# A change to a kernel

A Trainium2 kernel in Tile for eight cores. Each change is traced through the code before it is run; then its result is given, and at the end why.

## The inputs

From the reference program:

~~~python
D_MODEL = 1024
BATCH = 1
SEQ = 1024
DEPTH = 1
GRID_W = 64
N_HEADS_A = 8
HEAD_DIM = 64
W_ATTN = N_HEADS_A * HEAD_DIM
WIN_H = 8
WIN_W = 16
N_BLOCKS_B = 8
BLOCK_W = 64
W_LRU = N_BLOCKS_B * BLOCK_W
CONV_W = 4
C_LRU = 8.0
SPLITS = (W_ATTN, W_ATTN, W_ATTN, W_ATTN, W_LRU, W_LRU, D_MODEL, D_MODEL)
D_IN = sum(SPLITS)
ALPHA = (2 * DEPTH) ** 0.25
BETA = (8 * DEPTH) ** -0.25
LN_EPS = 1e-5
kernel_name = "hybrid_natten_rglru_deepnorm_encoder"
_drawn_inputs = setup_float32
def setup_float32(seed: int = 0) -> dict:
    key = jax.random.key(0)
    ks = jax.random.split(key, 16)
    f32 = jnp.float32
    D = D_MODEL
    x = jax.random.normal(ks[0], (BATCH, SEQ, D), f32)
    emb_ln_g = 1.0 + 0.01 * jax.random.normal(ks[1], (D,), f32)
    emb_ln_b = 0.01 * jax.random.normal(ks[2], (D,), f32)
    w_in = jax.random.normal(ks[3], (DEPTH, D, D_IN), f32) * D ** -0.5
    rpb = 0.1 * jax.random.normal(ks[4], (DEPTH, N_HEADS_A, 2 * WIN_H - 1, 2 * WIN_W - 1), f32)
    conv_w = jax.random.normal(ks[5], (DEPTH, CONV_W, W_LRU), f32) * CONV_W ** -0.5
    conv_b = 0.01 * jax.random.normal(ks[6], (DEPTH, W_LRU), f32)
    lru_gate_w = jax.random.normal(ks[7], (DEPTH, 2, 2, N_BLOCKS_B, BLOCK_W, BLOCK_W), f32) * BLOCK_W ** -0.5
    lru_gate_b = 0.01 * jax.random.normal(ks[8], (DEPTH, 2, 2, N_BLOCKS_B, BLOCK_W), f32)
    a_c = jax.random.uniform(ks[9], (DEPTH, 2, W_LRU), f32, 0.9, 0.999)
    a_base = a_c ** (1.0 / C_LRU)
    lru_lambda = jnp.log(a_base) - jnp.log1p(-a_base)
    w_branch_attn = jax.random.normal(ks[10], (DEPTH, W_ATTN, D), f32) * (W_ATTN ** -0.5) * BETA
    w_branch_lru = jax.random.normal(ks[11], (DEPTH, W_LRU, D), f32) * (W_LRU ** -0.5) * BETA
    b_merge = 0.01 * jax.random.normal(ks[12], (DEPTH, 2, D), f32)
    w_out = jax.random.normal(ks[13], (DEPTH, D, D), f32) * (D ** -0.5) * BETA
    ln_g = 1.0 + 0.01 * jax.random.normal(ks[14], (DEPTH, D), f32)
    ln_b = 0.01 * jax.random.normal(ks[15], (DEPTH, D), f32)
    return {"x": x, "emb_ln_g": emb_ln_g, "emb_ln_b": emb_ln_b, "w_in": w_in, "rpb": rpb,
            "conv_w": conv_w, "conv_b": conv_b, "lru_gate_w": lru_gate_w, "lru_gate_b": lru_gate_b,
            "lru_lambda": lru_lambda, "w_branch_attn": w_branch_attn, "w_branch_lru": w_branch_lru,
            "b_merge": b_merge, "w_out": w_out, "ln_g": ln_g, "ln_b": ln_b}
def setup_float32(seed=0):
    import zlib
    import numpy as np
    out = dict(_drawn_inputs(seed))
    spreads = {}
    factors = {'emb_ln_g': 5.257,
     'emb_ln_b': 4.091,
     'rpb': 8.0,
     'conv_b': 5.943,
     'lru_gate_b': 64.0,
     'w_branch_attn': 3.997,
     'b_merge': 35.963,
     'ln_g': 33.115,
     'ln_b': 32.956}
    for name, (base, spread) in spreads.items():
        noise = np.random.default_rng([zlib.crc32(name.encode()), seed]).standard_normal(out[name].shape)
        drawn = base * np.exp(spread * noise) if base else spread * noise
        out[name] = __import__('jax').numpy.asarray(drawn.astype(out[name].dtype))
    for name, factor in factors.items():
        out[name] = (out[name] * factor).astype(out[name].dtype)
    return out
def setup_inputs():
    return {k: jnp.asarray(v).astype(jnp.bfloat16) for k, v in setup_float32(0).items()}
~~~

## The kernel

This version passes the check below.

~~~python
import contextlib
import math
import ml_dtypes
import numpy as np
import concourse.bass as bass
import concourse.tile as tile
from concourse import mybir
from concourse.replica_groups import get_cc_xor_peer_info
F32 = mybir.dt.float32
BF = mybir.dt.bfloat16
ACT = mybir.ActivationFunctionType
OP = mybir.AluOpType
AX = mybir.AxisListType
ALPHA = 2.0 ** 0.25
EPS = 1e-5
BIG = -(2.0 ** 20)
S8 = ("core_a", "core_b", "hbm")
GROUPS = [list(range(8))]
def input_shard_spec():
    return {
        "rpb": (None, S8, None, None),
        "conv_w": (None, None, S8),
        "conv_b": (None, S8),
        "lru_gate_w": (None, None, None, S8, None, None),
        "lru_gate_b": (None, None, None, S8, None),
        "lru_lambda": (None, None, S8),
    }
def _mask_tables():
    rows, cols = 16, 64
    rs = np.clip(np.arange(rows) - 4, 0, 8)
    cs = np.clip(np.arange(cols) - 8, 0, 48)
    q = np.zeros((64, rows, cols), np.float32)
    k = np.zeros((64, rows, cols), np.float32)
    for a in range(9):
        q[a] = (rs == a)[:, None]
        kr = np.arange(rows)
        k[a] = np.where((kr >= a) & (kr < a + 8), 0.0, BIG)[:, None]
    for a in range(49):
        q[9 + a] = (cs == a)[None, :]
        kc = np.arange(cols)
        k[9 + a] = np.where((kc >= a) & (kc < a + 16), 0.0, BIG)[None, :]
    q = q.reshape(64, 2, 8, 4, 16)[:, :, ::-1, :, ::-1].transpose(0, 1, 3, 2, 4)
    return np.ascontiguousarray(q.reshape(64, 1024)).astype(ml_dtypes.bfloat16), k.reshape(64, 1024).astype(ml_dtypes.bfloat16)
def _route(arm, r, xor):
    p = get_cc_xor_peer_info(arm.logical, xor)
    return r ^ xor, p.peer_pid, p.peer_routing_id, p.peer_dma_mask
def _split_masks(routes):
    far = [i for i, t in enumerate(routes) if t[3] != 0xFFFF]
    near = [i for i, t in enumerate(routes) if t[3] == 0xFFFF]
    used = 0
    masks = [0] * len(routes)
    for i in far + near:
        n = 0
        for e in range(16):
            if n < 2 and (routes[i][3] >> e) & 1 and not (used >> e) & 1:
                masks[i] |= 1 << e
                used |= 1 << e
                n += 1
        assert n == 2
    return masks
def _ap(t, offset, dims):
    return bass.AP(t, offset, dims)
def kernel(tc, ins, outs):
    nc = tc.nc
    out = outs[0]
    x = ins["x"]
    w_in = ins["w_in"]
    ET = mybir.EngineType
    def hd(a):
        return a.tensor if isinstance(a, bass.AP) else a
    qm_np, km_np = _mask_tables()
    bf = ml_dtypes.bfloat16
    ident_d = nc.inline_tensor(np.eye(128).astype(bf), name="ident_c")
    qm_d = nc.inline_tensor(qm_np, name="qmask_c")
    km_d = nc.inline_tensor(km_np, name="kmask_c")
    sel = np.zeros((128, 2, 128), np.float32)
    sel[4:6, 0] = 1.0
    sel[64:128, 1, 0:64] = np.eye(64)
    sel_d = nc.inline_tensor(sel.reshape(128, 256).astype(bf), name="sel_c")
    pid = {}
    with contextlib.ExitStack() as es:
        cp = es.enter_context(tc.sbuf_pool(name="const", bufs=1))
        wk = es.enter_context(tc.sbuf_pool(name="work", bufs=2))
        wk4 = es.enter_context(tc.sbuf_pool(name="work4", bufs=4))
        pm = es.enter_context(tc.psum_pool(name="pmm", bufs=4))
        pt = es.enter_context(tc.psum_pool(name="ptr", bufs=3))
        pv = es.enter_context(tc.psum_pool(name="ppv", bufs=1))
        dp = es.enter_context(tc.tile_pool(name="dram", bufs=1, space=bass.MemoryType.DRAM))
        es.enter_context(tc.manual_schedule(engines={ET.PE, ET.Activation, ET.SP, ET.DVE}))
        def T(name, shape, dt=BF):
            return cp.tile(shape, dt, name=name)
        xall = T("xall", [128, 8, 1024])
        wr = T("wr", [128, 3, 8, 128])
        BASES = [2560, 2048, 512, 1024, 0, 1536]
        ident2 = T("ident2", [128, 128])
        ident = ident2[:, :]
        vecs = T("vecs", [32, 128])
        selt = T("selt", [128, 2, 128])
        def xload(t0, n):
            nc.sync.dma_start(xall[:, t0:t0 + n, :], x[0, t0 * 128:(t0 + n) * 128, :].rearrange("(i p) f -> p i f", p=128))
        def wslice(j):
            nc.sync.dma_start(wr[:, j // 2, :, 64 * (j % 2):64 * (j % 2) + 64], w_in[0].rearrange("(k p) c -> p k c", p=128)[:, :, bass.ds(pid["sp"] * 64 + BASES[j], 64)])
        xo = T("xo", [128, 1024])
        PAD = 160
        rpad = dp.tile([1, PAD * 2 + 465], BF, name="rpad")
        rph = ins["rpb"][0, 0].rearrange("a b -> (a b)").unsqueeze(0)
        rt = rpad[:, :]
        nc.sync.dma_start(ident2[:], ident_d[:, :])
        xload(0, 2)
        nc.sync.dma_start(vecs[0:8, :], ins["emb_ln_g"][:].rearrange("(k p) -> k p", p=128))
        nc.sync.dma_start(vecs[8:16, :], ins["emb_ln_b"][:].rearrange("(k p) -> k p", p=128))
        nc.sync.dma_start(vecs[16:32, :], ins["b_merge"][0].rearrange("t (k p) -> (t k) p", p=128))
        xload(2, 2)
        pid["sp"] = nc.sync.partition_id()
        for j in range(2):
            wslice(j)
        nc.sync.dma_start(xo[:], x[0, bass.ds(pid["sp"] * 128, 128), :])
        for j in range(2, 4):
            wslice(j)
        nc.sync.dma_start(selt[:], sel_d[:, :].rearrange("p (a b) -> p a b", a=2))
        for t in (4, 6):
            xload(t, 2)
        for j in range(4, 6):
            wslice(j)
        nc.sync.dma_start(rpad[:, PAD:PAD + 465], rph)
        nc.sync.dma_start(_ap(rt.tensor, rt.offset + 0, [[PAD + 465, 2], [1, PAD]]), _ap(rph.tensor, rph.offset, [[0, 2], [1, PAD]]))
        nc.scalar.preload_act_table_set("natural_log_exp_and_others")
        warm = T("warm", [128, 512])
        nc.vector.memset(warm[:], 0.0)
        epsc = T("epsc", [128, 4], F32)
        for c, val in enumerate((EPS, EPS / (ALPHA * ALPHA), 1e-30, math.log(0.5))):
            nc.vector.memset(epsc[:, c:c + 1], val)
        u2 = T("u2", [128, 1027])
        nc.gpsimd.memset(u2[:, 0:2], 0.0)
        nc.gpsimd.memset(u2[:, 1024:1027], 0.0)
        gw = T("gw", [128, 2, 128])
        nc.gpsimd.memset(gw[:], 0.0)
        bz = T("bz", [128, 8, 2])
        cw = T("cw", [128, 4])
        for d in range(2):
            nc.gpsimd.dma_start(cw[64 * d:64 * d + 64], _ap(hd(ins["conv_w"]), 0, [[1, 64], [64, 4]]), allow_slow_non_contiguous=True)
        lam = T("lam", [128, 1])
        nc.gpsimd.dma_start(lam[:], ins["lru_lambda"][0].rearrange("a c -> (a c)").unsqueeze(1))
        cb = T("cb", [128, 1])
        nc.gpsimd.dma_start(cb[:], _ap(hd(ins["conv_b"]), 0, [[0, 2], [1, 64], [1, 1]]), allow_slow_non_contiguous=True)
        gb = T("gb", [128, 2])
        qT = T("qT", [128, 1024])
        kT = T("kT", [128, 1024])
        def warmup(n):
            ps = pm.tile([128, 512], F32, name="mm")
            for _ in range(n):
                nc.tensor.matmul(ps[:], warm[:, 0:128], warm[:], start=True, stop=True)
        warmup(10)
        vT = T("vT", [128, 32], F32)
        vB = T("vB", [128, 16])
        hb = T("hb", [128, 16], F32)
        def vec_prep():
            vps = pm.tile([128, 32], BF, name="mm")
            nc.tensor.transpose(vps[:], vecs[:], ident[0:32, 0:32])
            nc.vector.tensor_copy(vB[:], vps[:, 0:16])
            nc.vector.tensor_copy(bz[:], vps[:, 0:16].rearrange("p (a k) -> p k a", a=2))
            nc.vector.tensor_copy(vT[:], vps[:])
            nc.vector.tensor_scalar(hb[:], vps[:, 16:32], 0.5, None, OP.mult)
        wrow = T("wrow", [128, 3, 128])
        wcol = T("wcol", [128, 3, 128])
        nc.gpsimd.memset(wcol[:], 0.0)
        def sums(cs):
            c0, n = cs[0], len(cs)
            ps = pm.tile([128, n, 2], F32, name="mm")
            for c in cs:
                for k in range(8):
                    nc.tensor.matmul(ps[:, c - c0, :], wr[:, c, k, :], bz[:, k, :], start=(k == 0), stop=(k == 7))
            cs_ = slice(c0, c0 + n)
            nc.vector.tensor_scalar(wcol[:, cs_, 0:2], ps[:, :, 0:1].broadcast_to([128, n, 2]), -1.0, None, OP.mult)
            nc.vector.scalar_tensor_tensor(wcol[:, cs_, 2:3], ps[:, :, 0:1], -1.0, wcol[:, cs_, 0:1], OP.mult, OP.subtract)
            nc.vector.tensor_copy(wcol[:, cs_, 3:4], ps[:, :, 1:2])
        stp = {}
        def sums_t_mm(cs):
            stp[cs[0]] = pm.tile([128, len(cs), 128], BF, name="mm")
            for c in cs:
                nc.tensor.transpose(stp[cs[0]][:, c - cs[0], :], wcol[:, c, :], ident)
        def sums_t_ev(cs):
            nc.vector.tensor_copy(wrow[:, cs[0]:cs[0] + len(cs), :], stp[cs[0]][:])
        xT = T("xT", [128, 8, 1024])
        mvs = T("mvs", [128, 2], F32)
        rstd = T("rstd", [128, 1], F32)
        cols = T("cols", [128, 128])
        rowo = T("rowo", [32, 128])
        rows6 = T("rows6", [128, 1024])
        nc.gpsimd.memset(cols[:], 0.0)
        nc.gpsimd.memset(rows6[32:64, :], 0.0)
        nc.gpsimd.memset(rows6[64:128, :], 0.0)
        rsb = T("rsb", [128, 1024], F32)
        def stats_a():
            st = wk.tile([128, 2, 6], F32, name="st")
            for c in range(2):
                nc.vector.bn_stats(st[:, c, :], xo[:, c * 512:(c + 1) * 512])
            nc.vector.bn_aggr(mvs[:], st[:].rearrange("p a b -> p (a b)"))
            lv = wk.tile([128, 1], F32, name="lv")
            nc.scalar.activation(lv[:], mvs[:, 1:2], ACT.Ln, bias=epsc[:, 0:1])
            nc.scalar.activation(rstd[:], lv[:], ACT.Exp, scale=-0.5)
            nc.scalar.activation(cols[:, 3:4], lv[:], ACT.Exp, scale=0.5)
            nc.vector.tensor_copy(cols[:, 0:3:2], mvs[:, 0:1].broadcast_to([128, 2]))
            nc.vector.tensor_tensor(cols[:, 1:2], mvs[:, 0:1], cols[:, 0:1], OP.subtract)
        def stats_b():
            nc.vector.tensor_copy(cols[:, 4:5], rstd[:])
            nc.vector.tensor_tensor(cols[:, 5:6], rstd[:], cols[:, 4:5], OP.subtract)
            nc.vector.scalar_tensor_tensor(mvs[:, 1:2], mvs[:, 0:1], -1.0, rstd[:], OP.mult, OP.mult)
        def stats_send():
            ps = pm.tile([128, 128], BF, name="mm")
            nc.tensor.transpose(ps[:], cols[:], ident)
            nc.vector.tensor_copy(rowo[:], ps[0:32, :])
            with tc.collective(replica_groups=GROUPS, shared_outs=[rows6[0:32, :]], sems=1) as cc:
                (recv,) = cc.sems
                for arm in tc.SwitchCoreId([ET.Pool], n=128):
                    r = arm.logical % 8
                    routes = [_route(arm, r, xr) for xr in range(8)]
                    masks = _split_masks(routes)
                    cc.remote_dma_fused([
                        bass.RemoteDMATransfer(dma_engine_mask=m, src=rowo[:],
                                               dst=bass.Dst(rows6[0:32, r * 128:(r + 1) * 128], rid=rid, pnc=pnc, write_sem=recv.sem))
                        for (dst, pnc, rid, _), m in zip(routes, masks)])
                cc.wait_inc(recv, 16, acquire=[rows6[0:32, :]])
        ho = T("ho", [128, 8, 128])
        xn = T("xn", [128, 1024])
        def own_norm():
            nc.vector.tensor_scalar(xn[:], xo[:], rstd[:], mvs[:, 1:2], OP.mult, OP.add)
        def own_tr():
            tp = pm.tile([128, 8, 128], BF, name="mm")
            for k in range(8):
                nc.tensor.transpose(tp[:, k, :], xn[:, k * 128:(k + 1) * 128], ident)
            return tp
        def own_ev(tp, ks):
            for k in ks:
                nc.vector.tensor_scalar(ho[:, k, :], tp[:, k, :], vT[:, k:k + 1], vT[:, 8 + k:9 + k], OP.mult, OP.add)
        rbp = {}
        def row_bc_mm(hf):
            rbp[hf] = pm.tile([128, 512], F32, name="mm")
            nc.tensor.matmul(rbp[hf][:], selt[:, 0, :], rows6[:, HS[hf]], start=True, stop=True)
        def row_bc_ev(hf):
            nc.scalar.activation(rsb[:, HS[hf]], rbp[hf][:], ACT.Copy)
        HS = [slice(0, 512), slice(512, 1024)]
        def tr_tiles():
            return [pt.tile([128, 2, 512], BF, name="tr") for _ in range(3)] + [pv.tile([128, 2, 512], BF, name="pv")]
        def tr_mm(trs, hf, kk, pr):
            for k2 in range(2):
                k = 2 * kk + k2
                for i in (2 * pr, 2 * pr + 1):
                    nc.tensor.transpose(trs[kk][:, k2, i * 128:(i + 1) * 128], xall[:, 4 * hf + i, k * 128:(k + 1) * 128], ident)
        def tr_ev(trs, hf, k, act):
            tr = trs[k // 2]
            if act:
                nc.scalar.activation(xT[:, k, HS[hf]], tr[:, k % 2, :], ACT.Copy, scale=vT[:, k:k + 1])
            else:
                nc.vector.tensor_scalar(xT[:, k, HS[hf]], tr[:, k % 2, :], vT[:, k:k + 1], None, OP.mult)
        def proj(hf, c, ps=None, ks=range(8)):
            if ps is None:
                ps = pm.tile([128, 512], F32, name="mm")
            for k in ks:
                nc.tensor.matmul(ps[:], wr[:, c, k, :], xT[:, k, HS[hf]], start=(k == 0), stop=False)
            return ps
        def proj_end(ps, hf, c):
            nc.tensor.matmul(ps[:], wrow[:, c, :], rows6[:, HS[hf]], start=False, stop=True)
        K0 = [0, 8, 24, 32]
        zb = T("zb", [64, 1024])
        szb = T("szb", [64, 1024])
        za = T("za", [128, 1024])
        sza = T("sza", [128, 1024])
        vN = T("vN", [128, 1024])
        vTt = T("vTt", [128, 4, 16, 32])
        def ev_u2(ps, hf):
            sl = HS[hf]
            nc.vector.tensor_tensor(u2[0:64, 2 + hf * 512:2 + hf * 512 + 512], ps[64:128, :], rsb[64:128, sl], OP.mult)
            nc.scalar.activation(u2[64:128, 1 + hf * 512:1 + hf * 512 + 512], u2[0:64, 2 + hf * 512:2 + hf * 512 + 512], ACT.Copy)
        def ev_zb(ps, hf):
            sl = HS[hf]
            nc.vector.tensor_tensor(zb[:, sl], ps[0:64, :], rsb[0:64, sl], OP.mult)
            nc.scalar.activation(szb[:, sl], zb[:, sl], ACT.Tanh, scale=0.5)
            nc.gpsimd.tensor_tensor(szb[:, sl], szb[:, sl], zb[:, sl], OP.mult)
            nc.gpsimd.tensor_tensor(szb[:, sl], szb[:, sl], zb[:, sl], OP.add)
        def ev_k(ps, hf):
            sl = HS[hf]
            nc.vector.scalar_tensor_tensor(kT[0:64, sl], ps[0:64, :], 0.125, rsb[0:64, sl], OP.mult, OP.mult)
        def ev_v(ps, hf):
            sl = HS[hf]
            nc.vector.scalar_tensor_tensor(vN[64:128, sl], ps[64:128, :], 0.25 / ALPHA, rsb[64:128, sl], OP.mult, OP.mult)
            vn3 = vN[:, :].rearrange("p (r c) -> p r c", c=64)
            for g in range(4):
                nc.gpsimd.tensor_copy(vTt[64:128, g, 8 * hf:8 * hf + 8, :], vn3[64:128, 8 * hf:8 * hf + 8, K0[g]:K0[g] + 32])
        def ev_q(ps, hf):
            sl = HS[hf]
            src = ps[0:64, :].rearrange("p (r g c) -> p r g c", g=4, c=16)[:, ::-1, :, ::-1]
            rsv = rsb[0:64, sl].rearrange("p (r g c) -> p r g c", g=4, c=16)[:, ::-1, :, ::-1]
            dst = qT[0:64, sl].rearrange("p (g r c) -> p r g c", g=4, c=16)
            nc.vector.tensor_tensor(dst, src, rsv, OP.mult)
        def ev_za(ps, hf):
            sl = HS[hf]
            nc.vector.tensor_tensor(za[64:128, sl], ps[64:128, :], rsb[64:128, sl], OP.mult)
        def silu_a(hf):
            sl = HS[hf]
            nc.scalar.activation(sza[64:128, sl], za[64:128, sl], ACT.Tanh, scale=0.5)
        def silu_m(hf):
            sl = HS[hf]
            nc.gpsimd.tensor_tensor(sza[64:128, sl], sza[64:128, sl], za[64:128, sl], OP.mult)
            nc.gpsimd.tensor_tensor(sza[64:128, sl], sza[64:128, sl], za[64:128, sl], OP.add)
        lsm = T("lsm", [128, 6], F32)
        gbh = T("gbh", [128, 2], F32)
        cbf = T("cbf", [128, 1], F32)
        dg = T("dg", [128, 2, 2, 64])
        def lru_consts_act():
            nc.scalar.activation(lsm[:, 0:1], lam[:], ACT.Abs)
            nc.scalar.activation(lsm[:, 1:2], lsm[:, 0:1], ACT.Exp, scale=-1.0)
            nc.scalar.activation(lsm[:, 2:3], lsm[:, 1:2], ACT.Ln, bias=1.0)
        def lru_consts():
            nc.vector.tensor_scalar(lsm[:, 3:4], lam[:], -1.0, 0.0, OP.mult, OP.max)
            nc.vector.tensor_tensor(lsm[:, 3:4], lsm[:, 3:4], lsm[:, 2:3], OP.add)
            nc.vector.tensor_scalar(lsm[:, 4:5], lsm[:, 3:4], -4.0, None, OP.mult)
            nc.vector.tensor_scalar(lsm[:, 5:6], lsm[:, 3:4], 4.0, None, OP.mult)
            nc.vector.tensor_scalar(gbh[:], gb[:], 0.5, None, OP.mult)
            nc.vector.tensor_copy(cbf[:], cb[:])
            for d in range(2):
                bc = [64, 2, 2, 64]
                nc.gpsimd.tensor_tensor(dg[64 * d:64 * d + 64], ident[64 * d:64 * d + 64, 64 * d:64 * d + 64].unsqueeze(1).unsqueeze(1).broadcast_to(bc),
                                        cw[64 * d:64 * d + 64, d:4:2].unsqueeze(2).unsqueeze(3).broadcast_to(bc), OP.mult)
        uc = T("uc", [128, 1024])
        tr_ = T("th_r", [128, 1024], F32)
        ti = T("th_i", [128, 1024], F32)
        la = T("la", [128, 1024], F32)
        lq = T("lq", [128, 1024], F32)
        lm = T("lm", [128, 1024], F32)
        hh = T("hh", [128, 1024])
        hl = T("hl", [128, 1], F32)
        def lru_conv(hf):
            ps = pt.tile([128, 512], F32, name="tr")
            for j in range(2):
                nc.tensor.matmul(ps[:], dg[:, j, :, :].rearrange("p a b -> p (a b)"), u2[:, hf * 512 + 2 * j:hf * 512 + 2 * j + 512], start=(j == 0), stop=(j == 1))
            nc.scalar.activation(uc[0:64, HS[hf]], ps[0:64, :], ACT.Identity, bias=cbf[0:64, :])
            nc.scalar.activation(uc[64:128, HS[1 - hf]], ps[64:128, ::-1], ACT.Identity, bias=cbf[64:128, :])
        def lru_gate(c, g, dst):
            ps = pt.tile([128, 512], F32, name="tr")
            nc.tensor.matmul(ps[:], gw[:, g, :], uc[:, HS[c]], start=True, stop=True)
            nc.scalar.activation(dst[:, HS[c]], ps[:], ACT.Tanh, scale=0.5, bias=gbh[:, g:g + 1])
        def lru_b(c):
            sl = HS[c]
            nc.scalar.activation(la[:, sl], tr_[:, sl], ACT.Exp, scale=lsm[:, 4:5], bias=lsm[:, 4:5])
            nc.scalar.activation(lq[:, sl], tr_[:, sl], ACT.Tanh, scale=lsm[:, 5:6], bias=lsm[:, 5:6])
            nc.gpsimd.tensor_tensor(lm[:, sl], la[:, sl], la[:, sl], OP.mult)
        def lru_i(c):
            sl = HS[c]
            nc.vector.scalar_tensor_tensor(ti[:, sl], ti[:, sl], 1.0, uc[:, sl], OP.add, OP.mult)
        def lru_m(c):
            sl = HS[c]
            nc.vector.scalar_tensor_tensor(lm[:, sl], lm[:, sl], 1.0, lq[:, sl], OP.add, OP.mult)
        def lru_sq(c):
            sl = HS[c]
            nc.scalar.activation(lm[:, sl], lm[:, sl], ACT.Ln, bias=epsc[:, 2:3])
            nc.scalar.activation(lm[:, sl], lm[:, sl], ACT.Exp, scale=0.5, bias=epsc[:, 3:4])
        def lru_x(c):
            sl = HS[c]
            if c == 0:
                nc.gpsimd.memset(lm[:, 0:1], 0.5)
            nc.gpsimd.tensor_tensor(ti[:, sl], ti[:, sl], lm[:, sl], OP.mult)
        def lru_scan(c):
            sl = HS[c]
            init = 0.0 if c == 0 else hl[:, 0:1]
            nc.vector.tensor_tensor_scan(hh[:, sl], la[:, sl], ti[:, sl], init, OP.mult, OP.add)
            if c == 0:
                nc.vector.tensor_copy(hl[:], hh[:, 511:512])
        yt = T("yt", [128, 1024])
        def lru_y(hf):
            sl = HS[hf]
            ps = pm.tile([128, 512], F32, name="mm")
            nc.tensor.matmul(ps[:], ident, hh[:, sl], start=True, stop=False)
            nc.tensor.matmul(ps[:], selt[:, 1, :], hh[:, HS[1 - hf]][:, ::-1], start=False, stop=True)
            nc.vector.scalar_tensor_tensor(yt[0:64, sl], ps[0:64, :], 0.25 / ALPHA, szb[:, sl], OP.mult, OP.mult)
        KIND = [0, 1, 1, 2]
        bias = T("bias", [128, 6, 384])
        ub = dp.tile([3, 16, 23 * 32], BF, name="ub")
        def late_small_loads():
            q = nc.gpsimd
            for d in range(2):
                q.dma_start(gb[64 * d:64 * d + 64], _ap(hd(ins["lru_gate_b"]), 128 * d, [[1, 64], [64, 2]]), allow_slow_non_contiguous=True)
            for d in range(2):
                q.dma_start(gw[64 * d:64 * d + 64, :, 64 * d:64 * d + 64],
                            ins["lru_gate_w"][0, d, :, 0].rearrange("g d e -> d g e"))
        wg = T("wg", [128, 8, 2048])
        wb = T("wb", [128, 4, 1024])
        wa = T("wa", [128, 4, 1024])
        wo = T("wo", [128, 8, 1024])
        lngb = T("lngb", [128, 2, 1024])
        def bulk_loads():
            q = nc.sync
            q.dma_start(qT[64:128, :], qm_d[:, :])
            q.dma_start(kT[64:128, :], km_d[:, :])
            ut = ub[:, :, :]
            for s in range(3):
                q.dma_start(ub[s].rearrange("p (r j) -> p r j", j=32),
                            _ap(rt.tensor, rt.offset + PAD - 4 * 31 - 8 * s, [[1, 16], [31, 23], [1, 32]]))
            def wgl(c):
                q.dma_start(wg[:, :, c * 512:(c + 1) * 512],
                            w_in[0].rearrange("(k p) c -> p k c", p=128)[:, :, 3072 + c * 512:3072 + (c + 1) * 512])
            wgl(0)
            for R in range(2):
                for s in range(3):
                    q.dma_start(bias[:, R * 3 + s, :],
                                _ap(ut.tensor, ut.offset + s * 16 * 736 + (4 - 4 * R) * 32, [[32, 8], [736, 16], [1, 384]]))
            for c in range(1, 4):
                wgl(c)
            q.dma_start(wb[:], ins["w_branch_lru"][0].rearrange("(j p) n -> p j n", p=128))
            q.dma_start(wa[:], ins["w_branch_attn"][0].rearrange("(j p) n -> p j n", p=128))
            q.dma_start(wo[:], ins["w_out"][0].rearrange("(k p) n -> p k n", p=128))
            q.dma_start(lngb[:, 0, :], _ap(hd(ins["ln_g"]), 0, [[0, 128], [1, 1024]]))
            q.dma_start(lngb[:, 1, :], _ap(hd(ins["ln_b"]), 0, [[0, 128], [1, 1024]]))
        va = T("va", [128, 4, 4, 128])
        nc.gpsimd.memset(va[:, :, :, 0:64], 0.0)
        k3 = kT[:, :].rearrange("p (r c) -> p r c", c=64)
        z3 = sza[:, :].rearrange("p (r c) -> p r c", c=64)
        y3 = yt[:, :].rearrange("p (r c) -> p r c", c=64)
        def v_tr():
            vps2 = pt.tile([128, 4, 4, 64], BF, name="tr")
            for rc in range(4):
                for g in range(4):
                    nc.tensor.transpose(vps2[:, rc, g, :], vTt[64:128, g, 4 * rc:4 * rc + 4, :].rearrange("p r c -> p (r c)"), ident[64:128, 64:128])
            nc.vector.tensor_copy(va[:, :, :, 64:128], vps2[:])
        def att_s(R, g):
            ps = pm.tile([128, 384], F32, name="mm")
            qs = slice(R * 512 + g * 128, R * 512 + g * 128 + 128)
            nc.tensor.matmul(ps[:], qT[:, qs], k3[:, 4 * R:4 * R + 12, K0[g]:K0[g] + 32], start=True, stop=False)
            nc.tensor.matmul(ps[:], ident, bias[:, R * 3 + KIND[g], :], start=False, stop=True)
            mx = wk4.tile([128, 1], F32, name="mx")
            nc.vector.tensor_reduce(mx[:], ps[:], AX.X, OP.max, negate=True)
            p = wk4.tile([128, 384], BF, name="p")
            sm = wk4.tile([128, 1], F32, name="sm")
            nc.scalar.activation(p[:], ps[:], ACT.Exp, bias=mx[:], accum_out=sm[:])
            return p, sm
        def att_n(pair):
            p, sm = pair
            rv = wk4.tile([128, 1], F32, name="rv")
            nc.vector.reciprocal(rv[:], sm[:])
            nc.vector.tensor_scalar(p[:], p[:], rv[:], None, OP.mult)
            return p
        def att_t(R, g, p, act=False):
            tp = pt.tile([128, 3, 128], BF, name="tr")
            for c in range(3):
                nc.tensor.transpose(tp[:, c, :], p[:, c * 128:(c + 1) * 128], ident)
            pT = wk4.tile([128, 3, 128], BF, name="pT")
            if act:
                nc.scalar.activation(pT[:], tp[:], ACT.Copy)
            else:
                nc.vector.tensor_copy(pT[:], tp[:])
            return pT
        def att_v(R, g, pT, po):
            for c in range(3):
                nc.tensor.matmul(po[:, g, :], va[:, R + c, g, :], pT[:, c, :], start=(c == 0), stop=(c == 2))
        def att_out(R, po):
            nc.vector.tensor_tensor(y3[64:128, 8 * R:8 * R + 8, :].rearrange("p r (g c) -> p g r c", c=16),
                                    po[64:128, :, ::-1].rearrange("p g (r c) -> p g r c", c=16),
                                    z3[64:128, 8 * R:8 * R + 8, :].rearrange("p r (g c) -> p g r c", c=16), OP.mult)
        sg = T("sg", [128, 16, 128])
        gps = {}
        def gate_mm(mc):
            if mc % 4 == 0:
                gps[mc // 4] = pt.tile([128, 4, 128], F32, name="tr") if mc // 4 == 1 else pm.tile([128, 4, 128], F32, name="mm")
            ps = gps[mc // 4]
            for k in range(8):
                nc.tensor.matmul(ps[:, mc % 4, :], wg[:, k, mc * 128:(mc + 1) * 128], ho[:, k, :], start=(k == 0), stop=(k == 7))
        def gate_act(b4):
            for m in range(4):
                mc = b4 * 4 + m
                nc.scalar.activation(sg[:, mc, :], gps[b4][:, m, :], ACT.Tanh, scale=0.5, bias=hb[:, mc:mc + 1])
        ybr = T("ybr", [128, 4, 128])
        yar = T("yar", [128, 4, 128])
        def send(cc, src, p0, dst_t, ranks, sem):
            for arm in tc.SwitchCoreId([ET.Pool], n=128):
                r = arm.logical % 8
                routes = [_route(arm, r, xr) for xr in range(8)]
                masks = _split_masks(routes)
                cc.remote_dma_fused([
                    bass.RemoteDMATransfer(dma_engine_mask=m, src=src[p0:p0 + 64, d * 128:(d + 1) * 128],
                                           dst=bass.Dst(dst_t[64 * (r % 2):64 * (r % 2) + 64, r // 2, :], rid=rid, pnc=pnc, write_sem=sem.sem))
                    for (d, pnc, rid, _), m in zip(routes, masks) if d in ranks])
        bps = {}
        def branch_b(hb2):
            pb = pt.tile([128, 4, 128], F32, name="tr")
            for m in range(4):
                mc = hb2 * 4 + m
                for j in range(4):
                    nc.tensor.matmul(pb[:, m, :], wb[:, j, mc * 128:(mc + 1) * 128], ybr[:, j, :], start=(j == 0), stop=(j == 3))
            bps[hb2] = pb
        mT = T("mT", [128, 8, 128])
        aps = {}
        def branch_a(hb2):
            pa = pt.tile([128, 4, 128], F32, name="tr")
            for m in range(4):
                mc = hb2 * 4 + m
                for j in range(4):
                    nc.tensor.matmul(pa[:, m, :], wa[:, j, mc * 128:(mc + 1) * 128], yar[:, j, :], start=(j == 0), stop=(j == 3))
            t1 = cp.tile([128, 4, 128], F32, name=f"t1_{hb2}")
            nc.vector.scalar_tensor_tensor(t1[:], sg[:, hb2 * 4:hb2 * 4 + 4, :], 1.0, pa[:], OP.add, OP.mult)
            aps[hb2] = t1
        def branch_m(hb2):
            t2 = wk.tile([128, 4, 128], F32, name="t2")
            nc.vector.scalar_tensor_tensor(t2[:], sg[:, 8 + hb2 * 4:12 + hb2 * 4, :], 1.0, bps[hb2][:], OP.add, OP.mult)
            nc.vector.tensor_tensor(mT[:, hb2 * 4:hb2 * 4 + 4, :], t2[:], aps[hb2][:], OP.add)
        trs = tr_tiles()
        for kk in range(4):
            tr_mm(trs, 0, kk, 0)
        vec_prep()
        warmup(3)
        late_small_loads()
        bulk_loads()
        for kk in range(4):
            tr_mm(trs, 0, kk, 1)
        for k in (0, 1, 4, 5):
            tr_ev(trs, 0, k, False)
        for k in (2, 3, 6, 7):
            tr_ev(trs, 0, k, True)
        stats_a()
        pz0 = proj(0, 0)
        stats_b()
        pk0 = proj(0, 1, None, range(6))
        stats_send()
        proj(0, 1, pk0, range(6, 8))
        own_norm()
        lru_consts_act()
        nc.scalar.preload_act_table_set("exp_and_others")
        sums([0, 1])
        trs = tr_tiles()
        for pr in range(2):
            for kk in range(4):
                tr_mm(trs, 1, kk, pr)
        sums_t_mm([0, 1])
        row_bc_mm(0)
        for k in (2, 3):
            tr_ev(trs, 1, k, True)
        row_bc_ev(0)
        for k in (0, 1):
            tr_ev(trs, 1, k, False)
        sums_t_ev([0, 1])
        for k in (4, 5, 6, 7):
            tr_ev(trs, 1, k, False)
        pz1 = proj(1, 0, None, range(4))
        proj_end(pz0, 0, 0)
        proj_end(pk0, 0, 1)
        row_bc_mm(1)
        row_bc_ev(1)
        proj(1, 0, pz1, range(4, 8))
        proj_end(pz1, 1, 0)
        ev_u2(pz0, 0)
        ev_zb(pz0, 0)
        sums([2])
        ev_u2(pz1, 1)
        ev_zb(pz1, 1)
        pq0 = proj(0, 2, None, range(4))
        sums_t_mm([2])
        sums_t_ev([2])
        proj(0, 2, pq0, range(4, 8))
        proj_end(pq0, 0, 2)
        lru_consts()
        ev_k(pk0, 0)
        ev_v(pk0, 0)
        lru_conv(0)
        lru_conv(1)
        ev_q(pq0, 0)
        ev_za(pq0, 0)
        op_ = own_tr()
        own_ev(op_, range(8))
        pk1 = proj(1, 1)
        proj_end(pk1, 1, 1)
        ev_k(pk1, 1)
        tiles = [(R, g) for R in range(2) for g in range(4)]
        ps_, pts, pns = {}, {}, {}
        lru_gate(0, 0, tr_)
        lru_gate(0, 1, ti)
        lru_gate(1, 0, tr_)
        ps_[0] = att_s(*tiles[0])
        lru_gate(1, 1, ti)
        ev_v(pk1, 1)
        pq1 = proj(1, 2, None, range(4))
        ps_[1] = att_s(*tiles[1])
        pns[0] = att_n(ps_[0])
        lru_i(0)
        proj(1, 2, pq1, range(4, 8))
        proj_end(pq1, 1, 2)
        ps_[2] = att_s(*tiles[2])
        lru_b(0)
        v_tr()
        ev_q(pq1, 1)
        pos_ = [pv.tile([128, 4, 128], F32, name="pv"), None]
        with tc.collective(replica_groups=GROUPS, shared_outs=[ybr[:], yar[:]], sems=2) as cc:
            sb_, sa_ = cc.sems
            for i in range(8):
                if i + 1 < 8:
                    pns[i + 1] = att_n(ps_[i + 1])
                pts[i] = att_t(*tiles[i], pns[i])
                if i == 0:
                    ev_za(pq1, 1)
                if i + 3 < 8:
                    ps_[i + 3] = att_s(*tiles[i + 3])
                if i > 0:
                    att_v(*tiles[i - 1], pts[i - 1], pos_[tiles[i - 1][0]])
                if i == 0:
                    lru_b(1)
                    lru_i(1)
                elif i == 1:
                    silu_a(0)
                    silu_a(1)
                    silu_m(0)
                    nc.scalar.preload_act_table_set("natural_log_exp_and_others")
                    lru_m(0)
                elif i == 2:
                    lru_sq(0)
                    lru_m(1)
                elif i == 3:
                    lru_sq(1)
                    lru_x(0)
                    silu_m(1)
                elif i == 4:
                    lru_x(1)
                    nc.scalar.preload_act_table_set("exp_and_others")
                    att_out(0, pos_[0])
                    send(cc, yt, 64, yar, range(0, 4), sa_)
                    pos_[1] = pv.tile([128, 4, 128], F32, name="pv")
                elif i == 5:
                    gate_act(0)
                elif i == 6:
                    lru_scan(0)
                gate_mm(i)
            att_v(*tiles[7], pts[7], pos_[1])
            att_out(1, pos_[1])
            send(cc, yt, 64, yar, range(4, 8), sa_)
            lru_scan(1)
            gate_act(1)
            for mc in range(8, 12):
                gate_mm(mc)
            lru_y(0)
            lru_y(1)
            send(cc, yt, 0, ybr, range(8), sb_)
            for mc in range(12, 16):
                gate_mm(mc)
            gate_act(2)
            gate_act(3)
            cc.wait_inc(sa_, 16, acquire=[yar[:]])
            cc.wait_inc(sb_, 16, acquire=[ybr[:]])
            branch_a(0)
            branch_a(1)
            branch_b(0)
            branch_m(0)
            branch_b(1)
            branch_m(1)
        nc.scalar.preload_act_table_set("natural_log_exp_and_others")
        fin = T("fin", [128, 1024])
        st2 = T("st2", [128, 3, 6], F32)
        parts = [(0, 512), (512, 768), (768, 1024)]
        pos = [pm.tile([128, c1 - c0], F32, name="mm") for c0, c1 in parts]
        for pi, (c0, c1) in enumerate(parts):
            for kc in range(c0 // 128, c1 // 128):
                nc.tensor.matmul(pos[pi][:, kc * 128 - c0:kc * 128 - c0 + 128], ho[:, kc, :], ident, start=(kc * 128 == c0), stop=False, skip_group_check=True)
        for kh in range(2):
            for pi, (c0, c1) in enumerate(parts):
                for k in range(4 * kh, 4 * kh + 4):
                    nc.tensor.matmul(pos[pi][:], mT[:, k, :], wo[:, k, c0:c1], start=False, stop=(k == 7), skip_group_check=True)
        for pi in range(3):
            nc.vector.bn_stats(st2[:, pi, :], pos[pi][:])
        mv2 = T("mv2", [128, 2], F32)
        nc.vector.bn_aggr(mv2[:], st2[:].rearrange("p a b -> p (a b)"))
        rs2 = T("rs2", [128, 1], F32)
        nmr = T("nmr", [128, 1], F32)
        tn = T("tn", [128, 512], F32)
        t1b = T("t1b", [128, 512])
        nc.scalar.activation(rs2[:], mv2[:, 1:2], ACT.Ln, bias=epsc[:, 1:2])
        nc.scalar.activation(rs2[:], rs2[:], ACT.Exp, scale=-0.5)
        for n in range(2):
            sl = slice(256 * n, 256 * n + 256)
            nc.vector.scalar_tensor_tensor(tn[:, sl], pos[0][:, sl], mv2[:, 0:1], lngb[:, 0, sl], OP.subtract, OP.mult)
            if n == 0:
                nc.vector.scalar_tensor_tensor(nmr[:], mv2[:, 0:1], -1.0, rs2[:], OP.mult, OP.mult)
            nc.vector.scalar_tensor_tensor(fin[:, sl], tn[:, sl], rs2[:], lngb[:, 1, sl], OP.mult, OP.add)
        for pi in (1, 2):
            nc.scalar.activation(t1b[:, 256 * (pi - 1):256 * pi], pos[pi][:], ACT.Identity, scale=rs2[:], bias=nmr[:])
        nc.vector.tensor_tensor(t1b[:], t1b[:], lngb[:, 0, HS[1]], OP.mult)
        nc.vector.tensor_tensor(fin[:, HS[1]], t1b[:], lngb[:, 1, HS[1]], OP.add)
        ga = xall
        FS = [slice(0, 256), slice(256, 512), slice(512, 1024)]
        with tc.collective(replica_groups=GROUPS, shared_outs=[ga[:]], sems=6) as cc:
            for arm in tc.SwitchCoreId([mybir.EngineType.Pool], n=128):
                r = arm.logical % 8
                if r == 0:
                    cc.wait_entry_barrier(synchronizes=[ga[:]])
                    for n in range(3):
                        cc.wait_inc(cc.sems[2 * n], 3 * 16, acquire=[ga[:, 1:4, FS[n]]])
                        cc.wait_inc(cc.sems[2 * n + 1], 4 * 8, acquire=[ga[:, 4:8, FS[n]]])
                else:
                    _, pnc, rid, mask = _route(arm, r, r)
                    for n in range(3):
                        cc.remote_dma(ga[:, r, FS[n]], fin[:, FS[n]], remote_sem=cc.sems[2 * n + (r >= 4)], pid=pnc, routing_id=rid, dma_engine_mask=mask)
        o3 = out[0].rearrange("(r p) f -> p r f", p=128)
        for arm in tc.SwitchCoreId([mybir.EngineType.SP], n=128):
            if arm.logical % 8 == 0:
                for n in range(3):
                    nc.sync.dma_start(o3[:, 0, FS[n]], fin[:, FS[n]])
                    nc.sync.dma_start(o3[:, 1:4, FS[n]], ga[:, 1:4, FS[n]])
                    nc.sync.dma_start(o3[:, 4:8, FS[n]], ga[:, 4:8, FS[n]])
~~~

## The check

Each version is built for the chip and then run in the instruction-level simulator with its race detector on. The run must end, and the outputs must be finite and agree with the reference within bounds. A version can fail by a data race, a semaphore race, a deadlock, NaN or inf, wrong values, a read of memory that it has not written, or a refusal by the build. The simulator fills memory that was never written with NaN and refuses most reads of bytes that still belong to an earlier tile. Tile gives a tile its slot at its first write; tiles of one tag take their slots in the order in which the code first writes them, while other ready work may be reordered; a deadlock over slots is found when the kernel is built.

## Change 1, to the kernel above

~~~diff
--- before.py
+++ after.py
@@ -353,8 +353,7 @@
             nc.vector.scalar_tensor_tensor(lm[:, sl], lm[:, sl], 1.0, lq[:, sl], OP.add, OP.mult)
         def lru_sq(c):
             sl = HS[c]
-            nc.scalar.activation(lm[:, sl], lm[:, sl], ACT.Ln, bias=epsc[:, 2:3])
-            nc.scalar.activation(lm[:, sl], lm[:, sl], ACT.Exp, scale=0.5, bias=epsc[:, 3:4])
+            nc.scalar.activation(lm[:, sl], lm[:, sl], ACT.Sqrt, scale=0.25)
         def lru_x(c):
             sl = HS[c]
             if c == 0:
@@ -530,16 +529,16 @@
             for kk in range(4):
                 tr_mm(trs, 1, kk, pr)
         sums_t_mm([0, 1])
-        row_bc_mm(0)
+        pz1 = proj(1, 0, None, range(4))
         for k in (2, 3):
             tr_ev(trs, 1, k, True)
-        row_bc_ev(0)
         for k in (0, 1):
             tr_ev(trs, 1, k, False)
         sums_t_ev([0, 1])
         for k in (4, 5, 6, 7):
             tr_ev(trs, 1, k, False)
-        pz1 = proj(1, 0, None, range(4))
+        row_bc_mm(0)
+        row_bc_ev(0)
         proj_end(pz0, 0, 0)
         proj_end(pk0, 0, 1)
         row_bc_mm(1)
@@ -548,6 +547,7 @@
         proj_end(pz1, 1, 0)
         ev_u2(pz0, 0)
         ev_zb(pz0, 0)
+        ev_k(pk0, 0)
         sums([2])
         ev_u2(pz1, 1)
         ev_zb(pz1, 1)
@@ -557,14 +557,13 @@
         proj(0, 2, pq0, range(4, 8))
         proj_end(pq0, 0, 2)
         lru_consts()
-        ev_k(pk0, 0)
         ev_v(pk0, 0)
         lru_conv(0)
         lru_conv(1)
         ev_q(pq0, 0)
         ev_za(pq0, 0)
         op_ = own_tr()
-        own_ev(op_, range(8))
+        own_ev(op_, range(4))
         pk1 = proj(1, 1)
         proj_end(pk1, 1, 1)
         ev_k(pk1, 1)
@@ -576,6 +575,7 @@
         ps_[0] = att_s(*tiles[0])
         lru_gate(1, 1, ti)
         ev_v(pk1, 1)
+        own_ev(op_, range(4, 8))
         pq1 = proj(1, 2, None, range(4))
         ps_[1] = att_s(*tiles[1])
         pns[0] = att_n(ps_[0])
@@ -601,28 +601,27 @@
                     att_v(*tiles[i - 1], pts[i - 1], pos_[tiles[i - 1][0]])
                 if i == 0:
                     lru_b(1)
-                    lru_i(1)
                 elif i == 1:
                     silu_a(0)
                     silu_a(1)
                     silu_m(0)
-                    nc.scalar.preload_act_table_set("natural_log_exp_and_others")
+                    lru_i(1)
+                elif i == 2:
                     lru_m(0)
-                elif i == 2:
+                    silu_m(1)
+                elif i == 3:
+                    lru_m(1)
+                elif i == 4:
+                    gate_act(0)
+                    nc.scalar.preload_act_table_set("sqrt_and_others")
                     lru_sq(0)
-                    lru_m(1)
-                elif i == 3:
                     lru_sq(1)
                     lru_x(0)
-                    silu_m(1)
-                elif i == 4:
                     lru_x(1)
                     nc.scalar.preload_act_table_set("exp_and_others")
                     att_out(0, pos_[0])
                     send(cc, yt, 64, yar, range(0, 4), sa_)
                     pos_[1] = pv.tile([128, 4, 128], F32, name="pv")
-                elif i == 5:
-                    gate_act(0)
                 elif i == 6:
                     lru_scan(0)
                 gate_mm(i)
~~~

### Trace

1. The diff, in order.
 - `lru_sq`: the Ln and Exp pair on `lm` becomes one `ACT.Sqrt` with `scale=0.25`.
 - Second half of the front end: `pz1 = proj(1, 0, None, range(4))` moves up, to directly after `sums_t_mm([0, 1])`. `row_bc_mm(0)` and `row_bc_ev(0)` move down, after the last `tr_ev`. Tag "mm" (4 slots), `xT`, `rsb`.
 - `ev_k(pk0, 0)` moves before `sums([2])`. Writes `kT[0:64, 0:512]`.
 - `own_ev` splits into k 0–3 and 4–7, the second part after `ev_v(pk1, 1)`. Holds `op_` longer.
 - Attention loop: `lru_i(1)`, `lru_m`, `silu_m(1)`, `gate_act(0)`, `lru_sq` and `lru_x(0)` move to other trips, and the set preload becomes "sqrt_and_others".

2. `lru_sq`: the old code gave exp(0.5·ln(lm+1e-30)+ln 0.5) = 0.5·sqrt(lm), and the new gives sqrt(0.25·lm), the same value. The input is (la²+1)·tanh(...). With `lsm[:, 5:6]` = 4·softplus ≥ 0 and a tanh gate of at least -1, the argument is nonnegative, so no negative root arises. Sqrt belongs to `sqrt_and_others`, which the preload selects.

3. Slots of "mm" around the moved `proj`. Live are `pz0`, `pk0` and `stp[0]`; `pz1` is the fourth. `rbp[0]` is next and needs `stp[0]` back, which `sums_t_ev([0, 1])` on DVE releases. That evacuation follows `tr_ev` k = 0, 1, whose PE transposes precede on the PE queue. `rbp[1]` then takes the slot `rbp[0]` leaves after `row_bc_ev(0)`. No slot cycle appears.

4. Operands of the moved `proj`: does its input exist? It runs `nc.tensor.matmul(ps[:], wr[:, c, k, :], xT[:, k, HS[hf]], start=(k == 0), stop=False)` with hf = 1, so it reads `xT[:, 0..3, 512:1024]`. The only writer of `xT` is `tr_ev`, through `xT[:, k, HS[hf]]`. Calls traced before the moved line are `tr_ev(trs, 0, k, ...)` for all eight k, and they write columns 0:512 only. The calls with hf = 1 now stand after it: k = 2, 3 on ScalarE, then k = 0, 1, then 4–7 on VectorE.

5. Could dependency tracking order those writes before the matmul anyway? Tracking takes the code's order of accesses. With the matmul written first, the pair is write-after-read: `tr_ev(trs, 1, 0, False)` waits for the matmul, not the reverse. PE is under `manual_schedule`, and its code order now puts the matmul ahead of its data. The first trip k = 0 reads `xT[:, 0, 512:1024]`, 512 columns by 128 partitions, with no writer anywhere earlier; k = 1, 2 and 3 repeat this.

6. Do those bytes hold anything harmless? `xT` comes from the "const" pool with bufs=1 under its own name, and no memset touches it. Columns 512:1024 are therefore never written at that point. The simulator holds NaN there, and the product would carry NaN into `pz1`, then `ev_u2(pz1, 1)` and `ev_zb(pz1, 1)`. The later `proj(1, 0, pz1, range(4, 8))` adds with start False, so it cannot clear it. The read itself is the first fault, on every schedule.

7. Remaining moves. `ev_k(pk0, 0)` comes after `proj_end(pk0, 0, 1)` and `row_bc_ev(0)`, so its inputs are ready. `op_` keeps one "mm" slot through `pk1`, `ps_[0]` and the start of `pq1`; `pk1` needs `ev_v(pk1, 1)` and `op_` needs `own_ev(op_, range(4, 8))`, both earlier than `pq1` in DVE order, so no cycle. `ho` is complete before `gate_mm(0)`.

8. Loop moves. `gate_act(0)` at trip 4 reads `gps[0]`, filled by `gate_mm` 0–3 at the end of trips 0–3. `lru_m(0)` at trip 2 and `lru_m(1)` at trip 3 precede both `lru_sq` calls at trip 4, and `lru_x(0)` and `lru_x(1)` follow them. `lru_scan(0)` stays at trip 6. `silu_m(1)` at trip 2 follows `silu_a(1)`. These hold.

9. Forecast: the single certain fault is the hoisted `proj`, which consumes the second half of `xT` before any evacuation fills it. A read of never-written memory comes first; NaN is its consequence, so a NaN report is the nearest alternative label.

Verdict before the run: it reads memory that it has not written, or goes out of bounds (chance of passing: 3 in 100).

### Result

The version read memory that it had not written, or went out of bounds.

~~~text
concourse.bass_interp.WorkerFailure: Worker process crashed during simulation: 1 (exit code 1), 2 (exit code 1), 3 (exit code 1), 4 (exit code 1), 5 (exit code 1), 6 (exit code 1), 7 (exit code 1), 8 (exit code 1)
Worker 1 raised RuntimeError: Attempt to read data for sbuf tensor xT_184 (id: 28) accessed memory that's uninitialized
(The other workers' errors are in this exception's `raised`, and on stderr.)
~~~

## Trying a fix

Steps 4 to 6 found this fault: `xT_184` in the message is the tile `xT`, whose columns 512:1024 the hoisted `pz1 = proj(1, 0, None, range(4))` reads. It must follow the hf = 1 evacuations of k 0 to 3, and can still precede `row_bc_mm(0)`.

~~~diff
--- before.py
+++ after.py
@@ -530,9 +530,9 @@
                 tr_mm(trs, 1, kk, pr)
         sums_t_mm([0, 1])
-        pz1 = proj(1, 0, None, range(4))
         for k in (2, 3):
             tr_ev(trs, 1, k, True)
         for k in (0, 1):
             tr_ev(trs, 1, k, False)
+        pz1 = proj(1, 0, None, range(4))
         sums_t_ev([0, 1])
         for k in (4, 5, 6, 7):
~~~

All four slices of `xT` that the first part of `pz1` reads are now written before it in code order. The "mm" order stays `stp[0]`, `pz1`, `rbp[0]`, `rbp[1]`: with `pz0` and `pk0` that is four live tiles, and `sums_t_ev([0, 1])` frees one for `rbp[0]` without needing any later tile. The remaining risk is a hidden fault in the attention loop, such as the Sqrt or its table set. Chance of passing: 90 in 100.

The patched version passed the check.

The run confirms that the write order was the only fault the check finds; the patched version was not run on a chip. The patch cures it: each of the four slices is written before `pz1` reads it. It gives up the hoist past those four evacuations, but keeps `pz1` ahead of `row_bc_mm(0)` and the evacuations of k 4 to 7. Directly before `row_bc_mm(0)` would also serve, with less of the hoist kept.

## Why change 1 failed

Tile derives its waits from the accesses in the order in which the code writes them, so a read gets a wait only for a writer that stands before it. Until the change, the matmuls stood after every hf = 1 `tr_ev`, and that order alone protected them. A chip would be harmed too (not run): the code makes the matmuls multiply whatever SBUF held, and `proj(1, 0, pz1, range(4, 8))` adds to that sum.

The trace in hindsight. The forecast was right. Steps 4 to 6 decided it.

Step 3 holds: with `pz0`, `pk0`, `stp[0]` and `pz1` live, all four "mm" slots are held. `stp[0]` is the only one of them freed before `proj_end(pz0, 0, 0)`, so `rbp[0]` does need the slot that `sums_t_ev([0, 1])` releases. The patched version keeps that order of tiles and passes, with the Sqrt of step 2 and the moves of steps 7 and 8 in place.

The result settles the doubt in step 9 between an unwritten read and NaN: the read is reported.

To carry over. When a matmul group, or any other reader, is hoisted past writes in a Tile kernel, list the slices it reads and check that each one's writer still stands earlier in the code, because a later writer gives no wait for the read.
